# A change to a kernel

A Trainium2 kernel in Tile. Each change is traced through the code before it is run; then its result is given, and at the end why.

## The inputs

From the reference program:

~~~python
D_MODEL = 1024
BATCH = 1
SEQ = 256
DEPTH = 2
N_A_LAYERS = DEPTH // 2
N_B_LAYERS = DEPTH - N_A_LAYERS
N_META = 16
EPS = 1e-6
NEG_INF = -1e30
D_FF = 2816
GLA_HEADS = 4
GLA_DK = D_MODEL // 2 // GLA_HEADS
GLA_DV = D_MODEL // GLA_HEADS
GLA_QK = GLA_HEADS * GLA_DK
GLA_V = GLA_HEADS * GLA_DV
GLA_RANK = 16
GLA_TAU = 16.0
GLA_IN = 2 * GLA_QK + 2 * GLA_V + GLA_RANK
CHUNK = 64
N_Q_HEADS = 16
N_KV_HEADS = 4
HEAD_DIM = 64
GROUP = N_Q_HEADS // N_KV_HEADS
WINDOW = 128
ROT_DIM = HEAD_DIM // 4
ROPE_THETA = 500000.0
DEPTH_2 = 1
HG_HEADS = 4
HG_DK = 128
HG_DV = 128
HG_KEY_WIDTH = HG_HEADS * HG_DK
HG_WIDTH = HG_HEADS * HG_DV
HG_CHUNK = 64
MB_HEADS = 8
MB_DH = 64
MB_WIDTH = MB_HEADS * MB_DH
MB_BLOCK = 256
MB_TOPK = 3
MB_QCHUNK = 16
REL_BUCKETS = 32
REL_MAX_DIST = 128
N_GROUPS = 4
EXPERTS_PER_GROUP = 8
N_EXPERTS = N_GROUPS * EXPERTS_PER_GROUP
TOP_K = 2
EXPERT_HIDDEN = 512
MOE_BLOCK = 128
DN_ALPHA = (2.0 * DEPTH_2) ** 0.25
DN_BETA = (8.0 * DEPTH_2) ** -0.25
def setup_inputs(seed=0):
    out = dict(first_inputs(seed))
    for name, value in second_inputs(seed + 1).items():
        if name != "x":
            out[name + "_2"] = value
    return out
def setup_inputs(seed=0):
    import zlib
    import numpy as np
    out = dict(_drawn_inputs(seed))
    spreads = {}
    factors = {'gla_norm': 2.706,
     'kv_norm': 3.182,
     'swa_sinks': 8.0,
     'b_in_2': 8.0,
     'lb_logits_2': 7.995,
     'hg_norm_g_2': 3.565,
     'rel_bias_2': 3.22,
     'b_group_2': 38.335,
     'b_expert_2': 24.197,
     'ln2_b_2': 2.809}
    for name, (base, spread) in spreads.items():
        noise = np.random.default_rng([zlib.crc32(name.encode()), seed]).standard_normal(out[name].shape)
        drawn = base * np.exp(spread * noise) if base else spread * noise
        out[name] = __import__('jax').numpy.asarray(drawn.astype(out[name].dtype))
    for name, factor in factors.items():
        out[name] = (out[name] * factor).astype(out[name].dtype)
    return out
~~~

## The kernel

This version passes the check below. Parts that the changes do not touch are left out, as marked.

~~~python
import math
from contextlib import ExitStack, contextmanager
import numpy as np
import concourse.bass as bass
import concourse.tile as tile
from concourse import mybir
F32 = mybir.dt.float32
F32R = mybir.dt.float32r
AF = mybir.ActivationFunctionType
ALU = mybir.AluOpType
AX = mybir.AxisListType.X
PSUM = bass.MemoryType.PSUM
P = 128
D = 1024
KT = D // P
NM = 16
S = 256
L = NM + S
# ... lines 19 to 21 left out
CH = 2048
HALF = 1024
NEG = -1e30
NE = 32
# ... lines 26 to 40 stand in the diff
        self.raw, self.n, self.parts = raw, n, {}
    def __call__(self, c, n):
# ... lines 43 to 48 stand in the diff
        self.V, self.TT = nc.vector, nc.vector.tensor_tensor
# ... lines 50 to 60 stand in the diff
        with ExitStack() as st:
            pool = lambda **k: st.enter_context(self.tc.tile_pool(**k))
            self.xp = pool(name="xp", bufs=1)
            self.h = self.xp.tile([P, KT, L], F32, name="h")
# ... lines 65 to 72 stand in the diff
            ap = self.A[k]
            shape = list(ap.shape)
            if k.startswith("mask_b"):
                n = shape[1] * shape[2]
                raw = self.raw.tile([P, CH], F32, tag="raw", name="raw_mask")[:, :n]
                self.nc.gpsimd.dma_start(raw, ap)
                t = pool.tile(shape, mybir.dt.uint8, name="c_" + k)
                self.V.tensor_copy(t, raw.rearrange("p (l t) -> p l t", t=P))
            else:
                t = pool.tile(shape, F32, name="c_" + k)
                self.nc.gpsimd.dma_start(t, ap)
            self.c[k] = t
    def mm(self, name="mm"):
        return self.pmm.tile([P, 512], F32, tag="mm", name=name)
    def ax(self, name="ax"):
        return self.pax.tile([P, 512], F32, tag="ax", name=name)
# ... lines 89 to 95 stand in the diff
    def split(self, hi, lo, src):
        self.nc.scalar.copy(hi, src)
        self.TT(lo, src, hi.bitcast(F32), op=ALU.subtract)
    def load(self, ap, n=CH, start=True):
        ring = self.rings[self.turn % len(self.rings)]
        self.turn += 1
        raw = ring.tile([P, CH], F32, tag="raw", name="raw")
        if start:
            self.nc.sync.dma_start(raw[:, :n], ap)
        return Weights(raw, n)
    def split_weights(self, w, native=()):
        for i, c in enumerate(range(0, w.n, HALF)):
# ... lines 108 to 110 left out
            ring = self.pairs[self.half % len(self.pairs)]
            self.half += 1
            hi = ring.tile([P, HALF], F32R, tag="whi", name="whi")
            lo = ring.tile([P, HALF], F32R, tag="wlo", name="wlo")
# ... lines 115 to 117 left out
    def weights(self, ap, n, native=()):
        return self.split_weights(self.load(ap, n), native)
    def mm3(self, ps, w, x, start, stop):
        self.mmul(ps, w[0], x[0], start=start, stop=False)
        self.mmul(ps, w[0], x[1], start=False, stop=False)
        self.mmul(ps, w[1], x[0], start=False, stop=stop)
    def rstd(self, parts, T, n, eps_tile, tag="rstd"):
        ps = self.ax("ps_sum")[:, :T]
# ... lines 126 to 128 left out
        self.act(s, ps, AF.Ln, bias=eps_tile, scale=1.0 / n)
        self.act(r0, s, AF.Exp, scale=-0.5)
# ... lines 131 to 133 left out
        self.TT(a, r0, r0, op=ALU.mult)
        self.TT(a, a, w, op=ALU.mult)
        r = self.work(T, tag)
        self.stt(r, a, 1.5, r0, op0=ALU.add, op1=ALU.mult)
# ... lines 138 to 149 left out
        ps = {}
# ... lines 151 to 172 left out
        pss = [self.mm("pt0"), self.mm("pt1")]
# ... lines 174 to 187 left out
        src = self.h[:, k, L - T :]
        hi, lo = self.xh[:, k, :T], self.xl[:, k, :T]
# ... lines 190 to 193 left out
        self.act(hi, src, AF.Copy, scale=g)
        self.stt(lo, src, g, hi.bitcast(F32), op0=ALU.mult, op1=ALU.subtract)
    def sum_sq(self, T):
        acc = self.work(T, "acc")
# ... lines 198 to 205 left out
    def out_proj(self, W, nk, x, T, j, half, nxt, nT, lead=False):
        y = self.y
        acc = self.work(T, "acc")
        last = []
# ... lines 210 to 233 left out
        gains = self.half_gains if half else self.gains
# ... lines 235 to 240 left out
    def ffn(self, T, layer, which, nxt, nT, r=None, between=None):
        nc, A = self.nc, self.A
# ... lines 243 to 245 left out
        R = [r]
        def first():
            R[0] = self.rstd_h(T) if r is None else r
        with self.tc.tile_pool(name="ffn", bufs=1) as fp:
# ... lines 250 to 276 left out
        pv = self.ax("pv")
# ... lines 278 to 285 left out
    def gla(self):
        nc, A, T = self.nc, self.A, L
        x = (self.xh, self.xl)
        ot = self.y
        R = []
        with self.tc.tile_pool(name="gla", bufs=1) as gp:
# ... lines 292 to 322 left out
        wlr = self.raw.tile([P, CH], F32, tag="raw", name="wlr")[:, : KT * NM]
# ... lines 324 to 327 left out
        ps = self.mm()[:NM, :T]
# ... lines 329 to 348 left out
        T, TT, stt, mmul, V = L, self.TT, self.stt, self.mmul, self.V
# ... lines 350 to 365 left out
        for n, (src, c) in enumerate(((bA, 1), (bB, 2), (bB, 3))):
            ex(qd[:, L + n * P : L + n * P + P], src, c, 1.0)
        ex(kd[:, :NM], b[:, :NM], 0, -1.0)
        for n, (src, c) in enumerate(((bA, 1), (bA, 2), (bB, 3))):
# ... lines 370 to 373 left out
        mult = dict(op0=ALU.mult, op1=ALU.mult)
# ... lines 375 to 382 left out
        pm = self.ax("pm")[:NM, :T]
# ... lines 384 to 389 left out
        at, am = w(3 * P, "gat"), w(T, "gam")[:NM]
# ... lines 391 to 414 left out
        ps = self.ax("ps_rope")[:, :T]
        self.mmul(ps, self.c["rot"], src, start=True, stop=True)
        a = self.t(T)
        self.TT(a, ps, sin, op=ALU.mult)
        b = self.t(T)
        self.TT(b, src, cos, op=ALU.mult)
        for rows, dst in dsts:
            self.TT(dst, a[rows], b[rows], op=ALU.add)
    def shared_kv(self):
# ... lines 424 to 428 left out
        R = []
# ... lines 430 to 439 left out
        first = lambda: R.append(self.rstd_h(T))
        self.linear(get, KT, 4, (self.xh, self.xl), T, evac, lead=True, first=first)
        return R[0]
    def swa(self):
        nc, A, T = self.nc, self.A, S
        x = (self.xh, self.xl)
        R = []
        with self.tc.tile_pool(name="swa", bufs=1) as sp:
# ... lines 448 to 475 left out
        neg, den, es, mx = (st[:, i] for i in range(4))
# ... lines 477 to 515 left out
        self.TT(den, den, es, op=ALU.add)
# ... lines 517 to 552 left out
        with self.tc.tile_pool(name="blk1", bufs=1) as self.blk:
# ... lines 554 to 571 left out
        lv = self.raw.tile([P, CH], F32, tag="raw", name="lv")[:, : 9 * P]
# ... lines 573 to 581 left out
        hot = self.raw.tile([P, CH], F32, tag="raw", name="hot")[:33, :384]
        nc.gpsimd.dma_start(hot, self.A["buckets"])
        ps = self.ax("ps_rb")[:8, :384]
        nc.tensor.matmul(ps, rb, hot, start=True, stop=True)
        val = self.raw.tile([P, CH], F32, tag="raw", name="val")[:8, :384]
# ... lines 587 to 590 left out
        src = bass.AP(scr.tensor, scr.offset, [[1, P], [384, 8], [1, 256]])
# ... lines 592 to 602 left out
    def lower_bound(self):
        V, TT, C = self.V, self.TT, self.c
        new = lambda n, name: self.blk.tile([P] + n, F32, name=name)
# ... lines 606 to 616 left out
    def mixers(self, right):
        nc, A, T = self.nc, self.A, S
        V, TT, stt, act, mmul = self.V, self.TT, self.stt, self.act, self.mmul
        C = self.c
# ... lines 621 to 625 left out
        with self.tc.tile_pool(name="mix", bufs=1) as mp:
            def t_(n, name, dt=F32, tag=None):
                return mp.tile([P] + n, dt, tag=tag or name, name=name)
# ... lines 629 to 652 left out
                        nc.tensor.transpose(pt[:, ns], f[:, ns], C["ident"])
# ... lines 654 to 692 left out
            raw2 = self.tc.tile_pool(name="raw2", bufs=RAW2, side="right")
# ... lines 694 to 723 left out
            def product(w, n, kk):
                ts = slice(n * P, n * P + P)
                for j in range(2):
                    wh, wl = w(kk % 2 * D + j * 512, 512)
                    mmul(z[n][j], ch[:, kk, ts], wh, start=kk == 0, stop=False)
                    mmul(z[n][j], cl[:, kk, ts], wh, start=False, stop=False)
                    mmul(z[n][j], ch[:, kk, ts], wl, start=False, stop=kk == KT - 1)
            for c in range(2):
                w = self.weights(A["w_out_2"][c], CH)
                for i in range(4):
                    product(w, i % 2, 2 * c + i // 2)
            for n in range(2):
                for kk in range(KT):
                    zk = z[n][kk // 4][:, kk % 4 * P : kk % 4 * P + P]
                    hk = self.h[:, kk, NM + n * P : NM + n * P + P]
                    mmul(zk, hk, self.scaled, start=False, stop=False)
            ws = [self.weights(A["w_out_2"][c], CH) for c in (2, 3)]
# ... lines 741 to 747 stand in the diff
        LV = C["levels"]
        hs = slice(2 * hp, 2 * hp + 2)
        for lv in range(9):
            if lv % 2 == 0 and lv < 8:
                exps = mp.tile([P, 2, 2, T], F32, tag="hex", name="hex", bufs=3)
                for i in range(2):
                    hc = slice((2 * hp + i) * P, (2 * hp + i) * P + P)
                    pe = self.ax("pe")
                    for n in range(2):
                        parts = ((0, lv + 1, 2),)
                        if lv == 0 and n == 0:
                            parts = ((0, 0, 1), (1, 2, 1))
                        for c, c0, cn in parts:
                            cols = LV[:, c0 * P : (c0 + cn) * P]
                            po = pe[:, (2 * n + c) * P : (2 * n + c + cn) * P]
# ... lines 763 to 816 left out
    def moba(self, mp, q, k, v, oh, ol):
        T = S
        V, mmul = self.V, self.mmul
        cols = (slice(0, P), slice(P, 3 * P))
# ... lines 821 to 848 left out
        po = {}
# ... lines 850 to 856 left out
                self.nc.tensor.transpose(pt[:, sl], s[:, sl], self.c["ident"])
# ... lines 858 to 864 left out
        for hd in range(8):
            nxt = scores(hd + 1) if hd < 7 else None
            values(hd, *s)
            s = nxt
    def layer_stats(self, pool, src):
        bs = pool.tile([P, 2, 6], F32, tag="bs", name="bs", bufs=2)
        for j in range(2):
            self.V.bn_stats(bs[:, j], src[j])
        mv = pool.tile([P, 2], F32, tag="mv", name="mv", bufs=2)
        self.V.bn_aggr(mv, bs)
        sd = pool.tile([P, 1], F32, tag="sd", name="sd", bufs=2)
# ... lines 876 to 918 stand in the diff
            m = t_([1], name + "m")
            V.reduce_max(m, src, axis=AX)
            oh = t_([n], name + "o")
            TT(oh, src, bc(m, n), op=ALU.is_ge)
            i = t_([1], name + "i")
            order = C["descend"][:, :n].rearrange("p (o n) -> p o n", o=1)
            TT(oh, oh, order.broadcast_to([P, 2, n]), op=ALU.mult)
# ... lines 926 to 928 left out
        gm, goh = first_max(gl, 4, "rg")
        pen = t_([4], "pen")
        ts_(pen, goh, -NEG, NEG, op0=ALU.mult, op1=ALU.add)
        sel, sel2 = t_([32], "sel"), t_([32], "sel2")
        for n in range(2):
            e4 = lambda ap: ap[:, n].rearrange("p (g e) -> p g e", g=4)
            p4 = pen[:, n].rearrange("p (g o) -> p g o", o=1).broadcast_to([P, 4, 8])
            TT(e4(sel), e4(el), p4, op=ALU.add)
        m1, o1 = first_max(sel, 32, "r1")
        stt(sel2, o1, 2 * NEG, sel, op0=ALU.mult, op1=ALU.add)
# ... lines 939 to 1085 stand in the diff
                for n in range(2):
                    pz = ps[:, z * 256 : z * 256 + 256]
                    xk = src[:, n, k * P : k * P + P]
                    mmul(pz, xk, G[q][:, n, :, 0], start=n == 0, stop=n == 1)
            return ps
        def gathered(q, k, ps, copy):
            xq[q, k] = tile_([P, 4, 2, CAP], "xq", XQ, F32R)
            copy(xq[q, k], ps.rearrange("p (z e c) -> p e z c", z=2, e=4))
        def gate_up(i, e, k, pss):
            xs = xq[e // 4, k][:, e % 4].rearrange("p z c -> p (z c)")
            product(i, pss, xs, k == 0, k == KT - 1)
        def copy_sums(pss):
            gs = tile_([P, 2, 512], "gs")
            for j in range(2):
                nc.scalar.copy(gs[:, j], pss[j])
            return gs
# ... lines 1102 to 1121 stand in the diff
            ]
            for n in range(2):
                nc.tensor.transpose(ps[:, n * P : n * P + P], ge[n], C["ident"])
            pw = ps[:, 2 * P : 2 * P + 1]
            for n in range(2):
                mmul(pw, ge[n], wgt[:, n, e : e + 1], start=n == 0, stop=n == 1)
            return ps
# ... lines 1129 to 1135 stand in the diff
            product(i, py, hT[:, k].rearrange("p z c -> p (z c)"), k == 0, k == 3)
        def weighted(py, ws):
            y = self.yp.tile([P, 2, 2, 512], F32R, tag="y", name="ye")
            for j in range(2):
                act(y[:, 0, j], py[j], AF.Copy, scale=ws)
                yh = y[:, 0, j].bitcast(F32)
                stt(y[:, 1, j], py[j], ws, yh, op0=ALU.mult, op1=ALU.subtract)
            return y
        def scatter(e, sT, y, n, j):
            st = sT[:, n * P : n * P + P]
# ... lines 1146 to 1192 stand in the diff
                if q + 1 < NE // 4:
                    for gk in GATHER.get((x, k), ()):
                        pend.setdefault("gather", []).append((q + 1, gk, gather(q + 1, gk)))
                if k < KT - 1:
# ... lines 1197 to 1204 stand in the diff
                for k in range(4):
                    down(i, k, py, hT)
                    i += 1
                    if e > 0 and KT + k in SCATTER:
# ... lines 1209 to 1227 stand in the diff
        V, TT = nc.vector, nc.vector.tensor_tensor
        mmul = nc.tensor.matmul
        with ExitStack() as st:
            pool = lambda **k: st.enter_context(self.tc.tile_pool(**k))
# ... lines 1232 to 1238 stand in the diff
            for n in range(2):
                nc.tensor.transpose(ps[:NE, n * P : n * P + P], over[:, n], C["ident"])
            V.tensor_copy(wT, ps[:NE, :S])
            scr = dr.tile([NE, S], F32, name="w_scr")
            nc.sync.dma_start(scr, wT)
            x1 = ov.tile([P, KT, S], F32, name="x1")
            for k in range(KT):
                ps = self.pm("ox")[:, :S]
                for n in range(2):
                    for z, src in enumerate((xth, xtl)):
                        sv = src[:, n, k * P : k * P + P].bitcast(F32)
                        pn = ps[:, n * P : n * P + P]
# ... lines 1251 to 1254 left out
            with self.tc.For_i(0, NE, 1) as e:
                wb = ov.tile([P, S], F32, name="wb")
                row = scr[bass.ds(e, 1), :]
# ... lines 1258 to 1262 left out
                    w = self.raw.tile([P, CH], F32, tag="raw", name="ow")
# ... lines 1264 to 1280 left out
                    w = self.raw.tile([P, CH], F32, tag="raw", name="ow")
# ... lines 1282 to 1293 left out
            for n in range(2):
                for j in range(2):
                    ps = self.pm("ot")
                    for k in range(4):
                        src = ya[:, j * 4 + k, n * P : n * P + P]
                        nc.tensor.transpose(ps[:, k * P : k * P + P], src, C["ident"])
                    t = ov.tile([P, 512], F32, name="ot")
                    V.tensor_copy(t, ps)
                    TT(acc[n][j], acc[n][j], t, op=ALU.add)
# ... lines 1303 to 1309 stand in the diff
            nc.sync.dma_start(self.h[:, k : k + n], self.A["h0"][:, k : k + n])
            for c in range(0 if half is None else 2):
                sl = slice(half * HALF, half * HALF + HALF)
                nc.sync.dma_start(self.early[c].raw[:, sl], w_in[0, c, :, sl])
        start(0, 2, 0)
# ... lines 1315 to 1321 stand in the diff
        self.eps6 = new([P, 1], "eps6")
        nc.vector.memset(self.eps6, EPS)
        self.eps5 = new([P, 1], "eps5")
# ... lines 1325 to 1332 stand in the diff
        w.reshape(K // P, P, M // cols, cols).transpose(2, 1, 0, 3)
    ).reshape(M // cols, P, K // P * cols)
def layouts(i):
    o = {}
    a = {k: np.asarray(v) for k, v in i.items()}
    h0 = np.concatenate([a["meta_tokens"], a["x"][0]], axis=0)
    o["h0"] = np.ascontiguousarray(h0.T.reshape(KT, P, L).transpose(1, 0, 2))
    gains = np.concatenate([a["norm_gains"].reshape(12, D), a["kv_norm"][None]])
# ... lines 1341 to 1369 left out
    cols = lambda x: [x[..., 0:1024], x[..., 1536:3072], x[..., 3584:]]
# ... lines 1371 to 1388 left out
    ln = np.concatenate([a["ln1_g_2"], a["ln1_b_2"]])
    o["ln1"] = np.ascontiguousarray(np.broadcast_to(ln, (P, 2, D)))
    wr = np.concatenate([a["w_group_2"][0], a["w_expert_2"][0]], axis=1)
    o["w_router"] = np.ascontiguousarray(wr.reshape(KT, P, 36).transpose(1, 0, 2))
    br = np.concatenate([a["b_group_2"][0], a["b_expert_2"][0]])
    o["b_router"] = np.ascontiguousarray(np.broadcast_to(br, (P, 36)))
    for name, src, n in (("w_gu", "w_gate_up_2", 4), ("w_dn", "w_down_2", 2)):
# ... lines 1396 to 1402 stand in the diff
    cos, sin = np.ones((2, 64, L), f), np.zeros((2, 64, L), f)
    cos[:, :8] = cos[:, 8:16] = np.cos(ang)
    sin[:, :8] = sin[:, 8:16] = np.sin(ang)
    o["cos"], o["sin"] = cos.reshape(P, L), sin.reshape(P, L)
    o["cos_q"] = np.ascontiguousarray(o["cos"][:, NM:] * f(0.125))
    o["sin_q"] = np.ascontiguousarray(o["sin"][:, NM:] * f(0.125))
# ... lines 1409 to 1433 left out
    for e in range(7):
        b = 64 >> e
        r = ti // (2 * b) * (2 * b) + b
        m = np.where(ti >= r, (si >= r) & (si <= ti), (si > ti) & (si < r))
        levels.append(m)
        masks.append((si // (2 * b) == ti // (2 * b)) & (si < r) & (ti >= r))
    masks.append(si == ti)
# ... lines 1441 to 1447 stand in the diff
def build(nc, A, out):
    with tile.TileContext(nc) as tc, ExitStack() as ctx:
        net = Net(nc, tc, A, ctx)
        with net.dense_pools():
            net.setup()
            net.first_block()
            dram = tc.tile_pool(name="dram", bufs=1, space=bass.MemoryType.DRAM)
            right = ExitStack()
            with tc.tile_pool(name="blk2", bufs=1) as net.blk, dram as net.dram:
# ... lines 1457 to 1465 left out
    arrays, A = {}, {}
    for name, a in layouts(inputs).items():
        arrays["in_" + name] = a
        A[name] = nc.dram_tensor(
            "in_" + name, a.shape, mybir.dt.from_np(a.dtype), kind="ExternalInput"
        ).ap()
# ... lines 1472 to 1475 left out
~~~

## The check

Each version is built for the chip and then run in the instruction-level simulator with its race detector on. The run must end, and the outputs must be finite and agree with the reference within bounds. A version can fail by a data race, a semaphore race, a deadlock, NaN or inf, wrong values, a read of memory that it has not written, or a refusal by the build. The simulator fills memory that was never written with NaN and refuses most reads of bytes that still belong to an earlier tile. Tile gives a tile its slot at its first write; tiles of one tag take their slots in the order in which the code first writes them, while other ready work may be reordered; a deadlock over slots is found when the kernel is built.

## Change 1, to the kernel above

~~~diff
--- before.py
+++ after.py
@@ -26,15 +26,21 @@
 CAP = 64
 ALPHA = 2.0 ** 0.25
 CUTS = ((0, NM), (NM, P), (NM + P, P))
-NATIVE_GU = (1,)
-NATIVE_DN = ()
+NATIVE = ((("gu", 1),), (("gu", 1), ("gu", 5)))
+TURN = 2
+SLOTS = 4
+HSPLIT = 5
+LAST = 2
+RAW = 5
 RAW2 = 6
+RAW3 = 1
 WHL2 = 1
 SCATTER = {2: (0, 0), 4: (0, 1), 8: (1, 0), 9: (1, 1)}
-XQ = 12
+XQ = 11
+ONE_HOT = {(0, 5): (0,), (0, 6): (1,), (1, 0): (2,), (1, 6): (3,)}
 GATHER = {
-    (0, 5): (0,), (0, 6): (1,), (1, 5): (2,), (2, 5): (3,),
-    (3, 4): (4,), (3, 5): (5,), (3, 6): (6,), (3, 7): (7,),
+    (1, 2): (0,), (1, 5): (1,), (2, 5): (2,),
+    (3, 3): (3,), (3, 4): (4,), (3, 5): (5,), (3, 6): (6,), (3, 7): (7,),
 }
 class Weights:
     def __init__(self, raw, n):
@@ -43,6 +49,76 @@
         hi, lo = self.parts[c // HALF]
         c %= HALF
         return hi[:, c : c + n], lo[:, c : c + n]
+class ExpertWeights:
+    def __init__(self, net):
+        self.net = net
+        self.pieces = []
+        for e in range(NE + 1):
+            if e < NE:
+                self.pieces += [("gu", e, k) for k in range(KT)]
+            if e:
+                self.pieces += [("dn", e - 1, k) for k in range(4)]
+        net.rings, net.turn = [net.raw2] * RAW2 + [net.raw] * RAW, 0
+        net.pairs, net.half = [net.whl] * 4, 0
+        self.chunks, self.left = [], [2] * (len(self.pieces) // 2)
+        self.nsplit = self.live = 0
+        self.loads()
+    def loads(self):
+        ring = len(self.net.rings)
+        while len(self.chunks) <= len(self.left):
+            n = len(self.chunks)
+            if n >= ring and self.left[n - ring]:
+                return
+            if n < len(self.left):
+                kind, e, k = self.pieces[2 * n]
+                src = self.net.A["w_gu" if kind == "gu" else "w_dn"][e, k // 2]
+            else:
+                src = self.net.A["ln2"]
+            self.chunks.append(self.net.load(src))
+    def native(self, i):
+        kind, e, k = self.pieces[i]
+        if (kind, e) == ("dn", NE - 1):
+            return k >= LAST
+        return (kind, k) in NATIVE[e % 2]
+    def splits(self, most=99):
+        net = self.net
+        while most and self.nsplit < len(self.pieces) and self.live < len(net.pairs):
+            i = self.nsplit
+            self.nsplit += 1
+            if self.native(i):
+                continue
+            ring = net.pairs[net.half % len(net.pairs)]
+            net.half += 1
+            hi = ring.tile([P, HALF], F32R, tag="whi", name="whi")
+            lo = ring.tile([P, HALF], F32R, tag="wlo", name="wlo")
+            w = self.chunks[i // 2]
+            net.split(hi, lo, w.raw[:, i % 2 * D : i % 2 * D + D])
+            w.parts[i % 2] = (hi, lo)
+            self.live += 1
+            most -= 1
+            self.used(i)
+    def used(self, i):
+        self.left[i // 2] -= 1
+        self.loads()
+    def product(self, i, pss, xs, first, last):
+        mmul = self.net.mmul
+        w = self.chunks[i // 2]
+        if self.native(i):
+            for j in range(2):
+                c = i % 2 * D + j * 512
+                wj = w.raw[:, c : c + 512]
+                mmul(pss[j], xs.bitcast(F32), wj, start=first, stop=last)
+            self.used(i)
+            return
+        hi, lo = w.parts[i % 2]
+        for part in (1, 0) if last else (0, 1):
+            for j in range(2):
+                sl = slice(j * 512, j * 512 + 512)
+                if part == 0:
+                    mmul(pss[j], xs, hi[:, sl], start=first, stop=last)
+                else:
+                    mmul(pss[j][:CAP], xs[:, :CAP], lo[:, sl], start=False, stop=False)
+        self.live -= 1
 class Net:
     def __init__(self, nc, tc, A, ctx):
         self.nc, self.tc, self.A, self.ctx = nc, tc, A, ctx
@@ -50,11 +126,15 @@
         self.stt, self.act = nc.vector.scalar_tensor_tensor, nc.scalar.activation
         self.mmul = nc.tensor.matmul
         self.c = {}
+        self.ordered = ctx.enter_context(ExitStack())
         pool = lambda name, bufs: ctx.enter_context(tc.tile_pool(name=name, bufs=bufs))
         self.const = pool("const", 1)
-        self.raw = pool("raw", 5)
+        self.raw = pool("raw", RAW)
         self.whl = pool("whl", 4)
         self.yp = pool("yp", 1)
+        xs = pool("xs", 1)
+        self.xh = xs.tile([P, KT, L], F32R, name="xh")
+        self.xl = xs.tile([P, KT, L], F32R, name="xl")
         self.rings, self.pairs, self.turn, self.half = [self.raw], [self.whl], 0, 0
     @contextmanager
     def dense_pools(self):
@@ -65,8 +145,6 @@
             self.tmp = pool(name="tmp", bufs=2)
             self.pmm = pool(name="pmm", bufs=5, space=PSUM)
             self.pax = pool(name="pax", bufs=3, space=PSUM)
-            self.xh = self.xp.tile([P, KT, L], F32R, name="xh")
-            self.xl = self.xp.tile([P, KT, L], F32R, name="xl")
             yield
     def consts(self, pool, names):
         for k in names:
@@ -89,7 +167,8 @@
     def t(self, n, bufs=7):
         return self.tmp.tile([P, L], F32, tag="t", name="t", bufs=bufs)[:, :n]
     def work(self, n, tag):
-        return self.tmp.tile([P, L], F32, tag=tag, name=tag)[:, :n]
+        bufs = 1 if tag == "rstd" else 2
+        return self.tmp.tile([P, L], F32, tag=tag, name=tag, bufs=bufs)[:, :n]
     def ln_exp(self, after):
         with self.tc.issue_after(after.ins):
             self.nc.scalar.preload_act_table_set("natural_log_exp_and_others")
@@ -741,7 +820,14 @@
             for n in range(2):
                 for kk in range(4, KT):
                     product(ws[kk // 2 - 2], n, kk)
-            return self.layer_norm_route(z, ln1)
+            self.expert_weights = ExpertWeights(self)
+            ET = mybir.EngineType
+            engines = {ET.PE, ET.Activation, ET.DVE}
+            self.ordered.enter_context(self.tc.manual_schedule(engines=engines))
+            rt = self.tc.tile_pool(name="rt", bufs=1, side="right")
+            self.rt_stack = self.ctx.enter_context(ExitStack())
+            self.rt = self.rt_stack.enter_context(rt)
+            return self.layer_norm_logits(z, ln1)
     def hgrn_scores(self, mp, at, hp, q, k, lfh, lfl):
         T = S
         V, TT, mmul, C = self.V, self.TT, self.mmul, self.c
@@ -876,43 +962,66 @@
         self.act(sd, mv[:, 1:2], AF.Sqrt, bias=self.eps5)
         self.V.reciprocal(sd, sd)
         return mv[:, 0:1], sd
-    def normalise(self, dst, src, mean, r, g, b):
-        self.stt(dst, src, mean, g, op0=ALU.subtract, op1=ALU.mult)
-        self.stt(dst, dst, r, b, op0=ALU.mult, op1=ALU.add)
-    def layer_norm_route(self, z, ln1):
+    def normalise(self, dst, src, stats, g, b):
+        mean, r = stats
+        cols = [slice(j * 512, j * 512 + 512) for j in range(2)]
+        for j, cs in enumerate(cols):
+            self.stt(dst[:, cs], src[j], mean, g[:, cs], op0=ALU.subtract, op1=ALU.mult)
+        for cs in cols:
+            self.stt(dst[:, cs], dst[:, cs], r, b[:, cs], op0=ALU.mult, op1=ALU.add)
+    def layer_norm_logits(self, z, ln1):
         xt = self.yp.tile([P, 2, D], F32, tag="y", name="xt")
+        flat = lambda x: x.rearrange("p k t -> p (k t)")[:, : 2 * D]
+        xth, xtl = (flat(x).rearrange("p (n d) -> p n d", n=2) for x in (self.xh, self.xl))
         xf = self.h
-        with self.tc.tile_pool(name="rt", bufs=1, side="right") as rt:
-            pl = self.ax("ps_l")
-            for n in range(2):
-                mean, r = self.layer_stats(rt, z[n])
-                for j in range(2):
-                    cs = slice(j * 512, j * 512 + 512)
-                    self.normalise(xt[:, n, cs], z[n][j], mean, r, ln1[0][:, cs], ln1[1][:, cs])
-                    pt = self.ax("px")
-                    for i in range(4):
-                        src = xt[:, n, j * 512 + i * P : j * 512 + i * P + P]
-                        self.nc.tensor.transpose(pt[:, i * P : i * P + P], src, self.c["ident"])
-                    xn = xf[:, 4 * j : 4 * j + 4, n * P : n * P + P]
-                    self.nc.scalar.copy(xn, pt.rearrange("p (i t) -> p i t", i=4))
-                for k in range(KT):
-                    self.mmul(
-                        pl[:, n * 36 : n * 36 + 36],
-                        xf[:, k, n * P : n * P + P],
-                        self.c["w_router"][:, k],
-                        start=k == 0,
-                        stop=k == KT - 1,
-                    )
-            return (xt,) + self.route(rt, pl)
-    def route(self, rt, pl):
-        nc = self.nc
-        V, TT, stt = nc.vector, nc.vector.tensor_tensor, nc.vector.scalar_tensor_tensor
+        rt = self.rt
+        pl = self.ax("ps_l")
+        hi = lambda n, cs: self.nc.scalar.copy(xth[:, n, cs], xt[:, n, cs])
+        def lo(n, cs):
+            self.TT(xtl[:, n, cs], xt[:, n, cs], xth[:, n, cs].bitcast(F32), op=ALU.subtract)
+        def features(n, j):
+            pt = self.mm("px")
+            for i in range(4):
+                src = xt[:, n, j * 512 + i * P : j * 512 + i * P + P]
+                self.nc.tensor.transpose(pt[:, i * P : i * P + P], src, self.c["ident"])
+            return pt
+        def keep(n, j, pt):
+            xn = xf[:, 4 * j : 4 * j + 4, n * P : n * P + P]
+            self.nc.scalar.copy(xn, pt.rearrange("p (i t) -> p i t", i=4))
+        def logits(n, j):
+            for k in range(4 * j, 4 * j + 4):
+                pn = pl[:, n * 36 : n * 36 + 36]
+                xk = xf[:, k, n * P : n * P + P]
+                wk = self.c["w_router"][:, k]
+                self.mmul(pn, xk, wk, start=k == 0, stop=k == KT - 1)
+        halves = [slice(j * 512, j * 512 + 512) for j in range(2)]
+        self.normalise(xt[:, 0], z[0], self.layer_stats(rt, z[0]), *ln1)
+        pts = [features(0, j) for j in range(2)]
+        for j in range(2):
+            keep(0, j, pts[j])
+        self.normalise(xt[:, 1], z[1], self.layer_stats(rt, z[1]), *ln1)
+        hi(0, slice(0, D))
+        for j in range(2):
+            logits(0, j)
+        lo(0, slice(0, D))
+        pts = [features(1, j) for j in range(2)]
+        for j in range(2):
+            hi(1, halves[j])
+            keep(1, j, pts[j])
+            logits(1, j)
+        for j in range(2):
+            lo(1, halves[j])
+        self.expert_weights.splits(2)
+        lg = rt.tile([P, 2, 36], F32, name="lg")
+        br = self.c["b_router"].rearrange("p (o e) -> p o e", o=1)
+        pv = pl[:, :72].rearrange("p (n e) -> p n e", n=2)
+        self.TT(lg, pv, br.broadcast_to([P, 2, 36]), op=ALU.add)
+        return xth, xtl, lg
+    def route(self, lg):
+        nc, rt, C = self.nc, self.rt, self.c
+        V, TT, stt, act = self.V, self.TT, self.stt, self.act
         ts_ = V.tensor_scalar
-        C = self.c
         t_ = lambda n, name: rt.tile([P, 2] + n, F32, name=name)
-        lg = t_([36], "lg")
-        br = C["b_router"].rearrange("p (o e) -> p o e", o=1).broadcast_to([P, 2, 36])
-        TT(lg, pl[:, :72].rearrange("p (n e) -> p n e", n=2), br, op=ALU.add)
         gl, el = lg[:, :, :4], lg[:, :, 4:]
         bc = lambda ap, n: ap.broadcast_to([P, 2, n])
         def first_max(src, n, name):
@@ -939,147 +1048,90 @@
         m2, o2 = first_max(sel2, 32, "r2")
         both = t_([32], "both")
         TT(both, o1, o2, op=ALU.add)
+        ge, ex = t_([4], "ge"), t_([1], "ex")
+        TT(ge, gl, bc(gm, 4), op=ALU.subtract)
+        TT(ex, m2, m1, op=ALU.subtract)
+        act(ge, ge, AF.Exp)
+        act(ex, ex, AF.Exp)
         small = lambda name, shape, dt=F32: self.const.tile([P] + shape, dt, name=name)
         rank, wgt = small("rank", [2, 32]), small("wgt", [2, 32])
-        mmul = nc.tensor.matmul
-        pr = self.ax("ps_rk")
+        pr = self.pm("ps_rk")
+        mmul = self.mmul
         mmul(pr[:, :32], C["before"], both[:, 0], start=True, stop=True)
         mmul(pr[:, 32:64], self.ones, both[:, 0], start=True, stop=False)
         mmul(pr[:, 32:64], C["before"], both[:, 1], start=False, stop=True)
         mmul(pr[:, 64:96], self.ones, both[:, 0], start=True, stop=False)
         mmul(pr[:, 64:96], self.ones, both[:, 1], start=False, stop=True)
-        stt(
-            rank,
-            pr[:, :64].rearrange("p (n e) -> p n e", n=2),
-            1.0,
-            both,
-            op0=ALU.add,
-            op1=ALU.mult,
-        )
-        ts_(rank, rank, -1.0, None, op0=ALU.add)
+        self.expert_weights.splits(1)
+        pv = pr[:, :64].rearrange("p (n e) -> p n e", n=2)
+        stt(rank, pv, 1.0, both, op0=ALU.add, op1=ALU.mult)
         cm = rt.tile([P, 1], F32, name="cm")
         V.reduce_max(cm, pr[:, 64:96], axis=AX)
         ci = small("ci", [1], mybir.dt.int32)
-        V.tensor_copy(ci, cm)
-        ge = t_([4], "ge")
-        TT(ge, gl, bc(gm, 4), op=ALU.subtract)
-        nc.scalar.activation(ge, ge, AF.Exp)
-        pg = t_([1], "pg")
-        V.reduce_sum(pg, ge, axis=AX)
-        ex = t_([1], "ex")
-        TT(ex, m2, m1, op=ALU.subtract)
-        nc.scalar.activation(ex, ex, AF.Exp)
-        den = t_([1], "den")
-        stt(den, ex, 1.0, pg, op0=ALU.add, op1=ALU.mult)
-        V.reciprocal(den, den)
-        TT(ex, ex, den, op=ALU.mult)
-        w2 = t_([32], "w2")
-        TT(wgt, o1, bc(den, 32), op=ALU.mult)
-        TT(w2, o2, bc(ex, 32), op=ALU.mult)
-        TT(wgt, wgt, w2, op=ALU.add)
-        return rank, wgt, ci
+        def weights():
+            V.tensor_copy(ci, cm)
+            pg, den = t_([1], "pg"), t_([1], "den")
+            V.reduce_sum(pg, ge, axis=AX)
+            stt(den, ex, 1.0, pg, op0=ALU.add, op1=ALU.mult)
+            V.reciprocal(den, den)
+            TT(ex, ex, den, op=ALU.mult)
+            TT(wgt, o1, bc(den, 32), op=ALU.mult)
+            TT(sel2, o2, bc(ex, 32), op=ALU.mult)
+            TT(wgt, wgt, sel2, op=ALU.add)
+            return wgt
+        return rank, ci, weights
     def pm(self, name):
         return self.pm_pool.tile([P, 512], F32, tag="pm", name=name)
-    def moe(self, xt, rank, wgt, ci, out):
+    def moe(self, xth, xtl, lg, out):
         nc, tc = self.nc, self.tc
         with ExitStack() as st:
             pool = lambda **k: st.enter_context(tc.tile_pool(reuse_waits="tile", **k))
-            mo = pool(name="moe", bufs=1)
-            self.rings, self.turn = [self.raw2] * RAW2 + [self.raw] * 5, 0
-            self.pairs, self.half = [self.whl] * 4, 0
+            whl2 = pool(name="whl2", bufs=WHL2)
+            self.pairs = [self.whl] * 4 + [whl2] * WHL2
+            raw3 = pool(name="raw3", bufs=RAW3)
+            self.rings = self.rings + [raw3] * RAW3
             pacc = pool(name="pacc", bufs=1, space=PSUM)
             self.pgu = pool(name="pgu", bufs=2, space=PSUM)
             self.pm_pool = pool(name="pm", bufs=2, space=PSUM)
-            xth = mo.tile([P, 2, D], F32R, name="xth")
-            xtl = mo.tile([P, 2, D], F32R, name="xtl")
-            ln2 = mo.tile([P, 2, D], F32, name="ln2")
-            nc.gpsimd.dma_start(ln2, self.A["ln2"])
             acc = [
                 [pacc.tile([P, 512], F32, name=f"acc{n}{j}") for j in range(2)]
                 for n in range(2)
             ]
             ml = dict(name="ml", bufs=1, reuse_waits="tile")
-            ET = mybir.EngineType
-            engines = {ET.PE, ET.Activation, ET.DVE}
-            with tc.tile_pool(**ml) as ml, tc.manual_schedule(engines=engines):
-                self.experts(ml, xt, xth, xtl, rank, wgt, acc)
+            with tc.tile_pool(**ml) as ml:
+                self.residual(xth, xtl, acc)
+                rank, ci, weights = self.route(lg)
+                wgt = self.experts(ml, xth, xtl, rank, weights, acc)
+                self.ordered.close()
             rv = nc.values_load(ci[0:1, 0:1])
             with tc.If(rv > CAP):
                 self.overflow(xth, xtl, rank, wgt, acc)
-            self.layer_norm_out(ln2, acc, out)
-    def experts(self, ml, xt, xth, xtl, rank, wgt, acc):
+            self.layer_norm_out(acc, out)
+    def residual(self, xth, xtl, acc):
+        for n in range(2):
+            for j in range(2):
+                cs = slice(j * 512, j * 512 + 512)
+                parts = ((self.sch, xth), (self.sch, xtl), (self.scl, xth))
+                for i, (s, x) in enumerate(parts):
+                    self.mmul(acc[n][j], s, x[:, n, cs], start=i == 0, stop=False)
+    def experts(self, ml, xth, xtl, rank, weights, acc):
         nc, A, C = self.nc, self.A, self.c
         V, TT, stt, mmul, act = self.V, self.TT, self.stt, self.mmul, self.act
         tile_ = lambda shape, tag, bufs=1, dt=F32: ml.tile(
             shape, dt, tag=tag, name=tag, bufs=bufs
         )
-        for n in range(2):
-            self.split(xth[:, n], xtl[:, n], xt[:, n])
-        sch, scl = (ml.tile([P, P], F32R, name=name) for name in ("sch", "scl"))
-        self.split(sch, scl, self.scaled)
-        fold = ml.tile([P, CAP], F32, name="fold")
-        TT(fold, C["ident"][:, :CAP], C["ident"][:, CAP:], op=ALU.add)
-        pieces = []
-        for e in range(NE + 1):
-            if e < NE:
-                pieces += [("gu", e, k) for k in range(KT)]
-            if e:
-                pieces += [("dn", e - 1, k) for k in range(4)]
-        nchunk = len(pieces) // 2
-        left, chunks, done = [2] * nchunk, [], {"split": 0, "live": 0}
-        def loads():
-            ring = len(self.rings)
-            while len(chunks) < nchunk and (
-                len(chunks) < ring or left[len(chunks) - ring] == 0
-            ):
-                kind, e, k = pieces[2 * len(chunks)]
-                src = A["w_gu"] if kind == "gu" else A["w_dn"]
-                chunks.append(self.load(src[e, k // 2]))
-        def native(i):
-            kind, _, k = pieces[i]
-            return k in (NATIVE_GU if kind == "gu" else NATIVE_DN)
-        def splits():
-            while done["split"] < len(pieces) and done["live"] < len(self.pairs):
-                i = done["split"]
-                done["split"] += 1
-                if native(i):
-                    continue
-                ring = self.pairs[self.half % len(self.pairs)]
-                self.half += 1
-                hi = ring.tile([P, HALF], F32R, tag="whi", name="whi")
-                lo = ring.tile([P, HALF], F32R, tag="wlo", name="wlo")
-                w = chunks[i // 2]
-                self.split(hi, lo, w.raw[:, i % 2 * D : i % 2 * D + D])
-                w.parts[i % 2] = (hi, lo)
-                done["live"] += 1
-                left[i // 2] -= 1
-                loads()
-        def product(i, pss, xs, first, last):
-            w = chunks[i // 2]
-            for j in range(2):
-                sl = slice(j * 512, j * 512 + 512)
-                if native(i):
-                    wj = w.raw[:, i % 2 * D + j * 512 : i % 2 * D + j * 512 + 512]
-                    mmul(pss[j], xs.bitcast(F32), wj, start=first, stop=last)
-                else:
-                    hi, lo = w.parts[i % 2]
-                    mmul(pss[j], xs, hi[:, sl], start=first, stop=False)
-                    mmul(pss[j], xs, lo[:, sl], start=False, stop=last)
-            if native(i):
-                left[i // 2] -= 1
-            else:
-                done["live"] -= 1
-            loads()
+        ew = self.expert_weights
+        product, splits = ew.product, ew.splits
         G, xq = {}, {}
-        def one_hot(q):
+        def one_hot(q, parts):
             es = slice(4 * q, 4 * q + 4)
-            G[q] = tile_([P, 2, 4, 2, CAP], "G", 2, F32R)
+            if 0 in parts:
+                G[q] = tile_([P, 2, 4, 2, CAP], "G", 2, F32R)
             io = C["iota"].rearrange("p (o c) -> p o c", o=1).broadcast_to([P, 4, CAP])
-            for z in range(2):
-                for n in range(2):
-                    col = rank[:, n, es].rearrange("p (e o) -> p e o", o=1)
-                    col = col.broadcast_to([P, 4, CAP])
-                    TT(G[q][:, n, :, z], io, col, op=ALU.is_equal)
+            for z, n in (divmod(i, 2) for i in parts):
+                col = rank[:, n, es].rearrange("p (e o) -> p e o", o=1)
+                col = col.broadcast_to([P, 4, CAP])
+                TT(G[q][:, n, :, z], io, col, op=ALU.is_equal)
         def gather(q, k):
             ps = self.pm("pg")
             for z, src in enumerate((xth, xtl)):
@@ -1102,20 +1154,18 @@
         def turn(ps, gs, j):
             for k in range(4):
                 po = ps[:, (4 * j + k) * CAP : (4 * j + k + 1) * CAP]
-                mmul(po, gs[:, j, k * P : k * P + P], fold, start=True, stop=True)
+                mmul(po, gs[:, j, k * P : k * P + P], self.fold, start=True, stop=True)
         def hidden(ps):
             sl = tile_([P, 4 * CAP], "sl")
             act(sl, ps[:, : 4 * CAP], AF.Silu)
-            hid = tile_([P, 4 * CAP], "hid")
-            TT(hid, sl, ps[:, 4 * CAP :], op=ALU.mult)
-            return hid
+            TT(sl, sl, ps[:, 4 * CAP :], op=ALU.mult)
+            return sl
         def hidden_split(hid):
             hT = tile_([P, 4, 2, CAP], "hT", 1, F32R)
             hv = hid.rearrange("p (k c) -> p k c", k=4)
             self.split(hT[:, :, 0], hT[:, :, 1], hv)
             return hT
-        def slots(e):
-            ps = self.pm("psT")
+        def slots(ps, e):
             ge = [
                 G[e // 4][:, n, e % 4].rearrange("p z c -> p (z c)").bitcast(F32)
                 for n in range(2)
@@ -1129,7 +1179,7 @@
         def slots_copy(ps):
             sT = tile_([P, 2 * P], "sT", 2, F32R)
             nc.scalar.copy(sT, ps[:, : 2 * P])
-            ws = tile_([P, 1], "ws")
+            ws = tile_([P, 1], "ws", 2)
             V.tensor_copy(ws, ps[:, 2 * P : 2 * P + 1])
             return sT, ws
         def down(i, k, py, hT):
@@ -1146,47 +1196,50 @@
             last = e == NE - 1
             mmul(acc[n][j], st, y[:, 0, j], start=False, stop=False)
             mmul(acc[n][j], st, y[:, 1, j], start=False, stop=last)
-        loads()
+        one_hot(0, (0, 1))
+        splits(1)
+        first = {}
+        def ahead(k):
+            if k >= 2:
+                copy = V.tensor_copy if k % 2 else nc.scalar.copy
+                gathered(0, k - 2, first.pop(k - 2), copy)
+            if k < KT:
+                first[k] = gather(0, k)
+        for k in range(4):
+            ahead(k)
         splits()
-        one_hot(0)
-        for n in range(2):
-            for j in range(2):
-                cs = slice(j * 512, j * 512 + 512)
-                for i, (s, x) in enumerate(((sch, xth), (sch, xtl), (scl, xth))):
-                    mmul(acc[n][j], s, x[:, n, cs], start=i == 0, stop=False)
+        one_hot(0, (2, 3))
+        wgt = weights()
+        self.rt_stack.close()
         pend = {}
-        for k in range(2):
-            pend[k] = gather(0, k)
         gs = prev = new = None
         i = 0
-        for e in range(-1, NE):
+        for e in range(-1, NE - 1):
             nxt = e + 1
             q, x = divmod(nxt, 4)
-            if nxt < NE:
-                pss = [self.pgu.tile([P, 512], F32, tag="gu", name="gu") for _ in range(2)]
+            pss = [self.pgu.tile([P, 512], F32, tag="gu", name="gu") for _ in range(2)]
             for k in range(KT):
-                if e < 0:
-                    gathered(0, k, pend.pop(k), V.tensor_copy if k % 2 else nc.scalar.copy)
-                if nxt < NE:
-                    gate_up(i, nxt, k, pss)
-                    i += 1
-                if e < 0 and k + 2 < KT:
-                    pend[k + 2] = gather(0, k + 2)
+                gate_up(i, nxt, k, pss)
+                i += 1
+                if e < 0 and k + 4 < KT + 2:
+                    ahead(k + 4)
                 for gq, gk, ps in pend.pop("gather", ()):
                     gathered(gq, gk, ps, nc.scalar.copy)
-                if k == 3 and x == 0 and q + 1 < NE // 4:
-                    one_hot(q + 1)
+                if (x, k) in ONE_HOT and q + 1 < NE // 4:
+                    one_hot(q + 1, ONE_HOT[x, k])
                 if e >= 0:
-                    if k == 1:
+                    if k == TURN:
                         ph = self.pm("pht")
                         turn(ph, gs, 0)
-                    elif k == 2:
+                    if k == TURN + 1:
                         turn(ph, gs, 1)
-                    elif k == 3:
+                    if k == SLOTS:
+                        pT = slots(self.pm("psT"), e)
+                    if k == TURN + 2:
                         hid = hidden(ph)
-                        pT = slots(e)
-                    elif k == 4:
+                    if k == HSPLIT:
                         hT = hidden_split(hid)
+                    if k == SLOTS + 1:
                         new = slots_copy(pT)
                 if e > 0 and k in SCATTER:
                     scatter(e - 1, *prev, *SCATTER[k])
@@ -1197,8 +1250,7 @@
                     splits()
             for gq, gk, ps in pend.pop("gather", ()):
                 gathered(gq, gk, ps, nc.scalar.copy)
-            if nxt < NE:
-                gs = copy_sums(pss)
+            gs = copy_sums(pss)
             splits()
             if e >= 0:
                 py = [self.pm("py") for _ in range(2)]
@@ -1209,19 +1261,39 @@
                         scatter(e - 1, *prev, *SCATTER[KT + k])
                     if k < 3:
                         splits()
-                prev = (new[0], weighted(py, new[1]))
-                splits()
+                if e < NE - 2:
+                    prev = (new[0], weighted(py, new[1]))
+                    splits()
+        e = NE - 1
+        ph, pT = (self.pgu.tile([P, 512], F32, tag="gu", name="last") for _ in range(2))
+        for j in range(2):
+            turn(ph, gs, j)
+        hid = hidden(ph)
+        slots(pT, e)
+        hT = hidden_split(hid)
+        last = slots_copy(pT)
+        y = weighted(py, new[1])
+        splits()
         for n in range(2):
             for j in range(2):
-                scatter(NE - 1, *prev, n, j)
-    def layer_norm_out(self, ln2, acc, out):
+                scatter(e - 1, new[0], y, n, j)
+        py = [self.pm("py") for _ in range(2)]
+        for k in range(4):
+            down(i + k, k, py, hT)
+        y = weighted(py, last[1])
+        for n in range(2):
+            for j in range(2):
+                scatter(e, last[0], y, n, j)
+        return wgt
+    def layer_norm_out(self, acc, out):
+        ln2 = self.expert_weights.chunks[-1].raw.rearrange("p (i d) -> p i d", i=2)
         with self.tc.tile_pool(name="ln", bufs=1) as ln:
             for n in range(2):
-                mean, r = self.layer_stats(ln, acc[n])
                 v = ln.tile([P, D], F32, tag="v", name="v", bufs=2)
+                stats = self.layer_stats(ln, acc[n])
+                self.normalise(v, acc[n], stats, ln2[:, 0], ln2[:, 1])
                 for j in range(2):
                     cs = slice(j * 512, j * 512 + 512)
-                    self.normalise(v[:, cs], acc[n][j], mean, r, ln2[:, 0, cs], ln2[:, 1, cs])
                     self.nc.sync.dma_start(out[n * P : n * P + P, cs], v[:, cs])
     def overflow(self, xth, xtl, rank, wgt, acc):
         nc, A, C = self.nc, self.A, self.c
@@ -1232,7 +1304,7 @@
             ov = pool(name="ov", bufs=1)
             dr = pool(name="ovd", bufs=1, space=bass.MemoryType.DRAM)
             over = ov.tile([P, 2, NE], F32, name="over")
-            V.tensor_scalar(over, rank, CAP - 0.5, None, op0=ALU.is_ge)
+            V.tensor_scalar(over, rank, CAP + 0.5, None, op0=ALU.is_ge)
             TT(over, over, wgt, op=ALU.mult)
             wT = ov.tile([NE, S], F32, name="wT")
             ps = self.pm("pw")
@@ -1303,7 +1375,8 @@
     def setup(self):
         nc = self.nc
         new = lambda shape, name: self.const.tile(shape, F32, name=name)
-        self.consts(self.const, ["gains", "ident"])
+        self.consts(self.xp, ["gains"])
+        self.consts(self.const, ["ident"])
         w_in = self.A["w_ffn_in"]
         self.early = [self.load(w_in[0, c], start=False) for c in range(2)]
         def start(k, n, half=None):
@@ -1315,7 +1388,7 @@
         start(2, 2)
         start(4, 4, 1)
         self.gains = self.c["gains"]
-        self.half_gains = new([P, 13, KT], "half_gains")
+        self.half_gains = self.xp.tile([P, 13, KT], F32, name="half_gains")
         nc.scalar.mul(self.half_gains, self.gains, 0.5)
         self.ones = new([P, P], "ones")
         nc.vector.memset(self.ones, 1.0)
@@ -1325,8 +1398,15 @@
         nc.vector.memset(self.eps5, 1e-5)
         self.mhalf_eps = {id(self.eps6): -0.5 * EPS, id(self.eps5): -0.5e-5}
         self.y = self.yp.tile([P, KT, L], F32, tag="y", name="y")
-        self.scaled = new([P, P], "scaled")
+        self.scaled = self.xp.tile([P, P], F32, name="scaled")
         nc.vector.tensor_scalar(self.scaled, self.c["ident"], ALPHA, None, op0=ALU.mult)
+        self.sch, self.scl = (
+            self.const.tile([P, P], F32R, name=name) for name in ("sch", "scl")
+        )
+        self.split(self.sch, self.scl, self.scaled)
+        self.fold = new([P, CAP], "fold")
+        ident = self.c["ident"]
+        self.TT(self.fold, ident[:, :CAP], ident[:, CAP:], op=ALU.add)
 def kmajor(w, cols):
     K, M = w.shape
     return np.ascontiguousarray(
@@ -1396,7 +1476,7 @@
         w = a[src][0].reshape(NE, n, 2, P, D).transpose(0, 1, 3, 2, 4)
         o[name] = np.ascontiguousarray(w).reshape(NE, n, P, CH)
     ln = np.concatenate([a["ln2_g_2"], a["ln2_b_2"]])
-    o["ln2"] = np.ascontiguousarray(np.broadcast_to(ln, (P, 2, D)))
+    o["ln2"] = np.ascontiguousarray(np.broadcast_to(ln.reshape(-1), (P, 2 * D)))
     f = np.float32
     inv = np.power(f(500000.0), -np.arange(0, 16, 2, dtype=f) / f(16))
     ang = np.arange(L, dtype=f)[None] * inv[:, None]
@@ -1441,7 +1521,7 @@
     o["levels"] = np.concatenate(levels, axis=1).astype(f)
     o["before"] = (si < ti).astype(f)
     row = lambda v: np.ascontiguousarray(np.broadcast_to(v, (P, len(v)))).astype(f)
-    o["iota"] = row(np.arange(CAP))
+    o["iota"] = row(np.arange(1, CAP + 1))
     o["descend"] = row(32 - np.arange(32))
     o["mask_b2"] = np.ascontiguousarray(np.stack(masks, axis=1)).astype(f)
     return o
~~~

### Trace

**Step 1. The diff in order.**
- Constants: `XQ` 12→11, `RAW3`, `NATIVE` by parity, `ONE_HOT`, new `GATHER`.
- `ExpertWeights`: raw ring 11 then 12, split pairs 4 then 5; `lo` products cover 64 rows.
- `xh`/`xl` move to pool `xs`; `rstd` tag gets one buffer.
- `manual_schedule` and `rt` open in `mixers`.
- `layer_norm_logits`: px tiles move from `ax` to `mm`.
- `route` moves into `moe`; rank loses its −1; `iota` becomes 1..64; overflow threshold becomes `CAP + 0.5`.
- `moe`: pools `whl2` and `raw3`; `mo` removed; ln2 rides as the last chunk.
- `experts`: new interleave and a peeled tail.
- `setup`: `gains`, `half_gains`, `scaled` go to `xp`; `sch`, `scl`, `fold` go to const.

**Step 2. Is rank consistent?** `stt(rank, pv, 1.0, both, ...)` gives (predecessors+1)·selected: 0 if unselected, otherwise 1 upward. `np.arange(1, CAP + 1)` never matches 0. Rank 65 is the first overflow, and 65 ≥ 64.5. `ci` comes from the counts and still meets `rv > CAP`. The three edits agree.

**Step 3. Views.** `xh` has 8·272 = 2176 columns, and `flat` takes 2048. It lives in `xs`, open through `moe`. All of `xth`/`xtl` is written: `hi(0)`, `lo(0)` whole, `hi(1)`, `lo(1)` by halves. `xt` is last read by `lo(1)`, before `ye` takes tag `y`.

**Step 4. PSUM in the norm.** If z fills four of the five `mm` slots, do two px fit? `normalise(xt[:, 0], z[0], ...)` ends the reads of z[0] before `features(0, j)`, so three slots are available. For n=1, z[1] has been read and the first two px have been copied by `keep`. No cycle. In `moe`, the banks are 4+2+2 = 8, after the dense pools close.

**Step 5. Raw ring growing from 11 to 12.** `__init__` loads chunks 0..10, so turn=11. `splits(2)` splits pieces 0 and 2; piece 1 is native in even experts, so left[0]=1 and `if n >= ring and self.left[n - ring]` returns. Could chunk 11 have taken slot 0? No: that needs the product of piece 1. In `moe` the ring is 12; `splits(1)` reaches `loads`, and chunk 11 goes to rings[11]=`raw3`. Chunk 12 goes to rings[0] once left[0]=0. Middle chunk 100 waits for left[88]. There are 384 pieces, 192 chunks; n=192 loads ln2 after left[180]=0, into rings[0], a `raw2` slot. Overflow's `ow` tiles are in `raw`, so ln2 survives.

**Step 6. Split pairs.** Pieces 0 and 2 take whl; `splits(1)` in `route` takes pairs[2] (piece 3), `splits(1)` in `experts` pairs[3] (piece 4), then `splits()` puts piece 5 in `whl2`. Live is 5. The sixth split waits on the product of the first, traced earlier, since `live` drops only in `product`. Split order equals product order, so in-order engines do not circle.

**Step 7. Product flags.** k=0 is never native: gu natives are 1 and 5, and the final dn natives are 2 and 3. k=0 issues `hi` with start over 128 rows, then `lo` onto rows 0..63. On the last split piece `lo` precedes `hi`, which carries stop. For dn31, k=3 is native and stops by itself. The dropped lo·lo term is negligible. By the Trainium skill's PSUM page, bits go per quadrant and column; the opening `hi` set all four quadrants.

**Step 8. Startup.** `one_hot(0, (0, 1))` writes z=0 for both n, which is all that `gather` reads. `ahead(0..3)` keeps two pm tiles open; `gathered(k-2)` precedes each later `gather(k)`. At trips k=0..5, `ahead(4..9)` copies xq 2..7; gate_up k=2 uses a copy made at trip 0, and k=7 one made at trip 5. `pr` has been read before the first gather needs a third slot. z=1 follows in `one_hot(0, (2, 3))`, before any `slots`. `weights()` runs before `rt_stack.close()` and before `slots` reads `wgt`.

**Step 9. G with two buffers.** G[q+1] is first written at x=0, k=5. Its slot is G[q−1]'s, last read by `slots` for e=4q−1 at k=4 of that same trip. It precedes by one k. G[q+1] z=0 is complete at (0,6), and the first gather is at (1,2).

**Step 10. xq with eleven slots.** (q+1,0..2) are the three spares. (q+1,3) is gathered at (3,3) and copied at (3,4); it needs xq[q,0], last used at (3,0). (q+1,7) is copied after k=7 and needs xq[q,4], used at k=4. All behind in program order.

**Step 11. pm with two slots, trip x=3.** k=2: pht. k=3: pg. k=4: pg copied first, psT takes its slot, `hidden` empties pht, next pg takes that. k=5: pg copied, psT copied, new pg. After k=7 the pending one is copied, then two py. At (1,2), pht and pg fill both, and pg is copied at k=3. Never a third.

**Step 12. Tail.** At e=30 scatter(29) finishes at keys 8 and 9, and py(30) stays open. Afterwards `ph` and `pT` take the gu slots, freed by `copy_sums`. hT(31) follows down(30); `sT` and `ws` have two buffers, for 30 and 31. `weighted(py, new[1])` is expert 30, since `new` is not reassigned. Then new py and `down(i + k, ...)` with i=380 reach 383. `scatter(31)` carries stop. y has one buffer, and its next write follows scatter(30).

**Step 13. Space.** Two raw3/whl2 units make this tight. whl 32768 + raw 40960 + raw2 49152 + y 8704 + xs 17408 + whl2 8192 + raw3 8192 = 165376. ml: G 8192 + xq 22528 + gs 4096 + sl 1024 + hT 2048 + sT 2048 + ws 64 = 40000. Sum 205376. Const: ident, ones, sch, scl 2048, fold 256, rank and wgt 512, small ones 96, iota 256, descend 128, before 512: 3808, plus up to 1312 if the router weights sit there. rt is about 2240. Total 211424 to 212736, against 208 KiB = 212992, the SBUF page's figure for trn2. It fits, narrowly, on the printed shapes.

**Step 14. Names and lifetimes.** `scaled`, `gains` and `half_gains` are used in dense code only. `descend` and `before` are now read after the dense pools close; the pool that holds them is in lines left out. The caller of `moe` is left out too; its arity must follow the new tuple. `rstd` with one buffer is safe if each r is consumed before the next; most users are left out. `normalise` and the in-place `TT(sl, sl, ps...)` have one PSUM tensor each, which is legal for VectorE.

**Step 15. Weighing.** No printed line gives a fault. The riskiest new access is the first write of G[q+1] over G[q−1], closed by `SLOTS = 4` against `(0, 5)`. Residual risk is the narrow space total and the unseen homes of `descend` and `before`, either of which would show at the build. The forecast is a pass.

Verdict before the run: it passes the check (chance of passing: 78 in 100).

### Result

The version passed the check.

## Why change 1 passed

A near version deadlocked:

~~~text
DeadlockException: Deadlock detected!
Tile ws_20052 (needed by I-20053, InstTensorCopy from kernel.py::1185) is waiting for a slot of tag 'ws' (without tag= or offset=, a tile's tag is its name) of pool 'ml' (bufs=1); all of that tag's slots are held by ws_19983.
If the tiles on a line above must be live at the same time, raise bufs= for their tag or give some of them another tag.
  line 1555, in kernel: build(nc, A, out)
  line 1531, in build: with tile.TileContext(nc) as tc, ExitStack() as ctx:
~~~

From that version to this one:

~~~diff
--- before.py
+++ after.py
@@ -115,10 +115,8 @@
             for j in range(2):
                 sl = slice(j * 512, j * 512 + 512)
-                rows = slice(j * CAP, j * CAP + CAP)
                 if part == 0:
                     mmul(pss[j], xs, hi[:, sl], start=first, stop=last)
                 else:
-                    xh = xs[:, :CAP]
-                    mmul(pss[j][rows], xh, lo[:, sl], start=False, stop=False)
+                    mmul(pss[j][:CAP], xs[:, :CAP], lo[:, sl], start=False, stop=False)
         self.live -= 1
 class Net:
@@ -1182,5 +1180,5 @@
             sT = tile_([P, 2 * P], "sT", 2, F32R)
             nc.scalar.copy(sT, ps[:, : 2 * P])
-            ws = tile_([P, 1], "ws")
+            ws = tile_([P, 1], "ws", 2)
             V.tensor_copy(ws, ps[:, 2 * P : 2 * P + 1])
             return sT, ws
~~~

The tail is where it could most easily have broken. It runs `last = slots_copy(pT)` for expert 31 before `y = weighted(py, new[1])` for expert 30, so two `ws` tiles must be live at once. `ws = tile_([P, 1], "ws", 2)` gives them two slots.

The near version had `tile_([P, 1], "ws")`, where `bufs=1`. Its message says `ws_20052`, needed by the `InstTensorCopy` I-20053, waits while `ws_19983` holds the only slot. These are likely the tiles of experts 31 and 30. The held tile is still to be read by the `act` and `stt` of `weighted`. That `stt` is on the same VectorE, after the copy in the order fixed by `manual_schedule`, so the slot never comes free. The rule comes from the message and the code: tiles live together need that many slots.

The earlier kernel had one slot too. There `new = slots_copy(pT)` at `k == 4` and `weighted(py, new[1])` at the end of the same trip kept one `ws` live, up to the last expert.

The other differing lines only move the `lo` sums of j=1 from rows 64..127 to rows 0..63. They take and free no tile, so they play no part in this deadlock. The build gave no program, so nothing would have reached a chip.

The trace in hindsight. The forecast was right. Step 12 decided it: it names the overlap of experts 30 and 31 and the two `ws` buffers, though it does not spell out the cycle that one buffer makes, and the last step ranks the write of G[q+1] as riskier.

Recounted: 384 pieces and 192 chunks, i=380 at the tail, 40000 bytes in `ml`, 205376 before const and `rt`, 212736 at most against about 208 KiB.

Step 4 assumed where z lies, and steps 13 and 14 rested on left-out lines. The pass settles, for the build and simulator, that space suffices and that `descend`, `before` and the one `rstd` buffer hold.

To carry over. When a peeled tail under a manual schedule prepares the next item before the previous one is consumed, count for each tag the tiles live at once against its `bufs`.
